# A change to a kernel

A Trainium2 kernel in raw Bass for eight cores. Each change is traced through the code before it is run; then its result is given, and at the end why.

## The inputs

From the reference program:

~~~python
D_MODEL = 2048
BATCH = 4
SEQ = 2048
DEPTH = 1
DEC_BATCH = 128
DEC_SEQ = 4
PAST_LEN = 16384
PAGE_SIZE = 128
CHUNK = 128
HEAD_DIM_A = 128
D_A = D_MODEL
H_A = D_A // HEAD_DIM_A
D_B = D_MODEL
K_CONV = 31
D_FF = 5632
EPS = 1e-6
SPLITS = (D_A, 2 * D_A, 2 * D_A + D_B, 2 * D_A + 2 * D_B, 2 * D_A + 2 * D_B + D_MODEL)
D_IN = 2 * D_A + 2 * D_B + 2 * D_MODEL
kernel_name = "hybrid_gmlp_conformer_conv_decode_step"
def setup_inputs(seed: int = 0) -> dict:
    key = jax.random.key(seed)
    ks = jax.random.split(key, 24)
    f32 = jnp.float32
    def nrm(k, shape, scale):
        return jax.random.normal(k, shape, f32) * scale
    def gain(k, shape):
        return 1.0 + 0.02 * jax.random.normal(k, shape, f32)
    L = DEPTH
    return {
        "x_prompt": nrm(ks[0], (BATCH, SEQ, D_MODEL), 1.0),
        "x_sample": nrm(ks[1], (DEC_BATCH, DEC_SEQ, D_MODEL), 1.0),
        "cache_conv": nrm(ks[2], (L, DEC_BATCH, K_CONV - 1, D_B), 0.5),
        "ffn1_norm": gain(ks[3], (L, D_MODEL)),
        "ffn1_w_gu": nrm(ks[4], (L, D_MODEL, 2 * D_FF), D_MODEL ** -0.5),
        "ffn1_w_down": nrm(ks[5], (L, D_FF, D_MODEL), D_FF ** -0.5),
        "mix_norm": gain(ks[6], (L, D_MODEL)),
        "w_in": nrm(ks[7], (L, D_MODEL, D_IN), D_MODEL ** -0.5),
        "w_s": nrm(ks[8], (L, H_A, CHUNK, CHUNK), CHUNK ** -0.5),
        "b_s": gain(ks[9], (L, H_A, CHUNK)),
        "ln_v_g": gain(ks[10], (L, D_A)),
        "ln_v_b": nrm(ks[11], (L, D_A), 0.02),
        "w_pa": nrm(ks[12], (L, D_A, D_MODEL), D_A ** -0.5),
        "w_dw": nrm(ks[13], (L, K_CONV, D_B), K_CONV ** -0.5),
        "b_dw": nrm(ks[14], (L, D_B), 0.02),
        "ln_c_g": gain(ks[15], (L, D_B)),
        "ln_c_b": nrm(ks[16], (L, D_B), 0.02),
        "w_pb": nrm(ks[17], (L, D_B, D_MODEL), D_B ** -0.5),
        "w_out": nrm(ks[18], (L, D_MODEL, D_MODEL), D_MODEL ** -0.5),
        "ffn2_norm": gain(ks[19], (L, D_MODEL)),
        "ffn2_w_gu": nrm(ks[20], (L, D_MODEL, 2 * D_FF), D_MODEL ** -0.5),
        "ffn2_w_down": nrm(ks[21], (L, D_FF, D_MODEL), D_FF ** -0.5),
        "final_norm": gain(ks[22], (D_MODEL,)),
    }
~~~

## The kernel

This version passes the check below. Parts that the changes do not touch are left out, as marked.

~~~python
import numpy as np
import concourse.bass as bass
import concourse.mybir as mybir
from concourse.bass_utils import run_bass_kernel_spmd
F32 = mybir.dt.float32
BF16 = mybir.dt.bfloat16
AF = mybir.ActivationFunctionType
ALU = mybir.AluOpType
D = 2048
KC = 16
DFF = 5632
NT = 1118
NB = 1088
EPS = 1e-6
ENGS = ["pe", "act", "dve", "pool", "sp"]
SEG_A = [(0, 364), (364, 364), (728, 390)]
SEG_B = [(0, 364), (364, 364), (728, 360)]
XOFF = [0, 23296, 46592]
PV_F1, PV_MIX, PV_F2, PV_FIN, PV_LCG, PV_LCB, PV_LVG, PV_LVB = range(8)
PV_BDW = 8 * 16
NPV = 8 * 16 + 64
NSLOT = 4
SLOT_B = 8192
SKEW = 3
OFF_PV = 0
OFF_ONES = OFF_PV + NPV * 4
OFF_EPS = OFF_ONES + 256
OFF_WST = OFF_EPS + 16
OFF_MS = OFF_WST + 4096
OFF_MSKC = OFF_MS + 2048
OFF_VST = OFF_MSKC + 64
OFF_MV = OFF_VST + 1728
OFF_RS = OFF_MV + 80
OFF_NM = OFF_RS + 48
OFF_SLOTS = 9280
assert OFF_NM + 48 <= OFF_SLOTS
OFF_A = OFF_SLOTS + NSLOT * SLOT_B
OFF_V = OFF_A
OFF_US = OFF_A + 36864
OFF_B = OFF_A + 71680
OFF_T = OFF_B + 71552
T_BYTES = 27520
ARENA_B = OFF_T + T_BYTES
class Plan:
    def __init__(self):
        self.q = {e: [] for e in ENGS}
        self.n = {e: 0 for e in ENGS}
        self.waited = {e: {} for e in ENGS}
        self.dcnt = {}
        self.needed = {e: set() for e in ENGS}
    def wait(self, eng, ev):
        if ev is None:
            return
        k, v = ev
        if self.waited[eng].get(k, 0) >= v:
            return
        self.waited[eng][k] = v
        if k in self.needed:
            self.needed[k].add(v)
        self.q[eng].append(("wait", k, v))
    def op(self, eng, fn, deps=()):
        for d in deps:
            self.wait(eng, d)
        self.n[eng] += 1
        self.q[eng].append(("op", fn, self.n[eng]))
        return (eng, self.n[eng])
    def dma(self, eng, out, in_, semkey, deps=()):
        for d in deps:
            self.wait(eng, d)
        c = self.dcnt.get(semkey, 0) + 16
        self.dcnt[semkey] = c
        self.q[eng].append(("dma", out, in_, semkey))
        return (semkey, c)
    def last(self, eng):
        return (eng, self.n[eng]) if self.n[eng] > 0 else None
class Ring:
    def __init__(self, items):
        self.items = items
        self.i = 0
        self.free = [[] for _ in items]
    def get(self):
        idx = self.i % len(self.items)
        self.i += 1
        return idx, self.items[idx], list(self.free[idx])
    def release(self, idx, events):
        self.free[idx] = [e for e in events if e is not None]
def build_program():
    nc = bass.Bass("TRN2", target_bir_lowering=False)
    def din(name, shape):
        return nc.dram_tensor(name, shape, F32, kind="ExternalInput").ap()
    def dout(name, shape):
        return nc.dram_tensor(name, shape, F32, kind="ExternalOutput").ap()
# ... lines 93 to 120 left out
    xsp = [nc.dram_tensor("xsp%d" % s, [128, KC, SEG_A[s][1]], F32, kind="Internal").ap() for s in range(3)]
    gd = nc.dram_tensor("gd", [KC, 128, 4, 280], BF16, kind="Internal").ap()
    cd = nc.dram_tensor("cd", [KC, 128, 4, 272], BF16, kind="Internal").ap()
    P = Plan()
    with nc.sbuf_tensor("arena", [128, ARENA_B // 4], F32) as arena, \
            nc.psum_tensor("ps", [128, 8, 512], F32) as ps:
        def view(off, shape, dt=F32):
            esz = 4 if dt == F32 else 2
            n = int(np.prod(shape))
            a = arena[:, off // 4:(off + n * esz) // 4]
            if dt != F32:
                a = a.bitcast(dt)
            if len(shape) == 2:
                a = a.rearrange("p (a b) -> p a b", a=shape[0])
            elif len(shape) == 3:
                a = a.rearrange("p (a b c) -> p a b c", a=shape[0], b=shape[1])
            return a
        PV = view(OFF_PV, [NPV])
        ONES = view(OFF_ONES, [128], BF16)
        EPSV = view(OFF_EPS, [4])
        WST = view(OFF_WST, [16, 128], BF16)
        MS = view(OFF_MS, [16, 64], BF16)
        MSKC = view(OFF_MSKC, [32], BF16)
        WP = view(OFF_T + 19840, [KC, 144], BF16)
        VST = view(OFF_VST, [9, 48])
        MV = view(OFF_MV, [9, 2])
        RS = view(OFF_RS, [9])
        NM = view(OFF_NM, [9])
        slots = [view(OFF_SLOTS + i * SLOT_B, [4096], BF16) for i in range(NSLOT)]
        X1 = [view(OFF_A + XOFF[s], [KC, SEG_A[s][1]]) for s in range(3)]
        X2 = [view(OFF_B + XOFF[s], [KC, SEG_B[s][1]]) for s in range(3)]
        H = view(OFF_B, [KC, NT], BF16)
        HID1 = view(OFF_B + 35776, [11, NT], BF16)
        CN = view(OFF_B + 35776, [KC, NB], BF16)
        H2 = view(OFF_US, [KC, NB], BF16)
        HID2 = view(OFF_A, [11, NB], BF16)
        V = view(OFF_V, [9, D], BF16)
        MM_ = view(OFF_V, [KC, NB], BF16)
        US = view(OFF_US, [KC, NB], BF16)
        RSTD = view(OFF_T, [1120])
        SQR = Ring([view(OFF_T + 4480 + i * 784, [392], BF16) for i in range(4)])
        TMPS = Ring([view(OFF_T + 7616 + i * 1568, [392]) for i in range(3)])
        banks = Ring([ps[:, b, :] for b in range(6)])
        stat_banks = Ring([ps[:, b, :] for b in (6, 7)])
        wring = Ring(slots)
        def mm(out, lhsT, rhs, start, stop, deps=()):
            return P.op("pe", lambda e: e.matmul(out, lhsT, rhs, start=start, stop=stop), deps)
        def act(out, in_, func, deps=(), **kw):
            return P.op("act", lambda e: e.activation(out=out, in_=in_, func=func, **kw), deps)
        def tt(out, in0, in1, op, deps=()):
            return P.op("dve", lambda e: e.tensor_tensor(out=out, in0=in0, in1=in1, op=op), deps)
        def ts(out, in0, s1, s2, op0, op1, deps=()):
            return P.op("dve", lambda e: e.tensor_scalar(out=out, in0=in0, scalar1=s1, scalar2=s2,
                                                         op0=op0, op1=op1), deps)
        def stt(out, in0, scalar, in1, op0, op1, deps=()):
            return P.op("dve", lambda e: e.scalar_tensor_tensor(out=out, in0=in0, scalar=scalar, in1=in1,
                                                                op0=op0, op1=op1), deps)
        def recip(out, in_, deps=()):
            return P.op("dve", lambda e: e.reciprocal(out=out, in_=in_), deps)
        def memset(out, val, deps=()):
            return P.op("dve", lambda e: e.memset(out, val), deps)
        def pvc(g, k):
            return PV[:, g * 16 + k:g * 16 + k + 1]
        wseq = []
# ... lines 185 to 195 left out
        wahead = []
        def wissue(after=()):
            if wseq:
                src, n = wseq.pop(0)
                idx, slot, free = wring.get()
                wahead.append((idx, slot, P.dma("pool", slot[:, 0:n], src, "w%d" % idx, deps=free + list(after))))
        def wnext():
            return wahead.pop(0)
        def wdone(idx, events):
            wring.release(idx, events)
            wissue()
        def wk(slot):
            return slot[:, 0:4096].rearrange("p (k n) -> p k n", n=256)
        e_ones = memset(ONES, 1.0)
        e_eps = memset(EPSV, EPS)
        e_mv = memset(MV, 1.0)
        x_ev = {}
        def load_tokens(s, after=()):
            for g in range(4):
                x_ev[(s, g)] = P.dma("sp", X1[s][:, 4 * g:4 * g + 4, :], xin[s][:, 4 * g:4 * g + 4, :],
                                     "x%d_%d" % (s, g), deps=after)
        load_tokens(0)
        ev_pv = P.dma("sp", PV, pv_d, "c_pv")
        def rms_steps(gidx, Xs, Hout, segs, s, xdep, out):
            x0, n = segs[s]
            st = {}
            def square(k):
                si, sq, sfree = SQR.get()
                ea = act(sq[:, 0:n], Xs[s][:, k, 0:n], AF.Square, deps=[xdep(s, k)] + sfree)
                st[k] = (si, sq, ea)
            def step(k):
                def run():
                    if k == 0:
                        bi, bk, bfree = stat_banks.get()
                        st["bank"] = (bi, bk)
                        for q in range(3):
                            square(q)
                    else:
                        bfree = []
                    if k + 3 < KC:
                        square(k + 3)
                    si, sq, ea = st[k]
                    bi, bk = st["bank"]
                    lm = mm(bk[:, 0:n], ONES, sq[:, 0:n], k == 0, k == KC - 1, deps=[ea, e_ones] + bfree)
                    SQR.release(si, [lm])
                    st["mm"] = lm
                return run
            def finish():
                bi, bk = st["bank"]
                ea = act(RSTD[:, x0:x0 + n], bk[:, 0:n], AF.Sqrt, deps=[st["mm"], e_eps], bias=EPSV[:, 0:1],
                         scale=1.0 / D)
                stat_banks.release(bi, [ea])
                er = recip(RSTD[:, x0:x0 + n], RSTD[:, x0:x0 + n], deps=[ea])
                for k in range(KC):
                    o = Hout[:, k, x0:x0 + n] if Hout is not None else Xs[s][:, k, 0:n]
                    out[(s, k)] = stt(o, Xs[s][:, k, 0:n], pvc(gidx, k), RSTD[:, x0:x0 + n], ALU.mult, ALU.mult,
                                      deps=[er, ev_pv])
            return [step(k) for k in range(KC)] + [finish]
        def run_steps(steps, n):
            for _ in range(min(n, len(steps))):
                steps.pop(0)()
        def ffn(segs, Hv, HID, Xs, hready, seg_steps, tail_steps, dn_seg, x_final, hook, first_order):
            hid = {}
            hid_free = {0: None, 1: None, 2: None}
            def unit(slot, lev, jj, s, steps):
                x0, n = segs[s]
                W = wk(slot)
                gi_, bg, gfree = banks.get()
                ui_, bu, ufree = banks.get()
                lg = lu = None
                for k in range(KC):
                    lg = mm(bg[:, 0:n], W[:, k, 0:128], Hv[:, k, x0:x0 + n], k == 0, k == KC - 1,
                            deps=[lev, hready[(s, k)]] + (gfree if k == 0 else []))
                ti, tmp, tfree = TMPS.get()
                ea = act(tmp[:, 0:n], bg[:, 0:n], AF.Silu, deps=[lg] + tfree)
                banks.release(gi_, [ea])
                run_steps(steps, 3)
                for k in range(KC):
                    lu = mm(bu[:, 0:n], W[:, k, 128:256], Hv[:, k, x0:x0 + n], k == 0, k == KC - 1,
                            deps=(ufree if k == 0 else []))
                ed = tt(HID[:, jj, x0:x0 + n], tmp[:, 0:n], bu[:, 0:n], ALU.mult, deps=[ea, lu, hid_free[s]])
                banks.release(ui_, [ed])
                TMPS.release(ti, [ed])
                hid[s] = ed
                run_steps(steps, 3)
                return lu
            def down(W, m, mi, s, lev):
                x0, n = segs[s]
                bi, bk, bfree = banks.get()
                ld = None
                for jj in range(11):
                    ld = mm(bk[:, 0:n], W[:, jj, mi * 128:(mi + 1) * 128], HID[:, jj, x0:x0 + n], jj == 0, jj == 10,
                            deps=[lev, hid[s]] + (bfree if jj == 0 else []))
                ed = stt(Xs[s][:, m, 0:n], bk[:, 0:n], 0.5, Xs[s][:, m, 0:n], ALU.mult, ALU.add, deps=[ld])
                banks.release(bi, [ed])
                hid_free[s] = ld
                return ld, ed
            for gi in range(4):
                if gi == 0:
                    held = []
                    for jj in range(SKEW):
                        if not wahead:
                            wissue(hook("w", jj))
                        held.append(wnext())
                        hook("wl", jj, held[jj][2])
                    if not wahead:
                        wissue()
                    for (s, jj) in first_order:
                        wi, slot, lev = held[jj]
                        if (s, jj) == (1, 0):
                            run_steps(seg_steps.get(1, []), 99)
                        if (s, jj) == (2, 0):
                            run_steps(seg_steps.get(2, []), 99)
                        nxt = 1 if (s, jj) in first_order[:first_order.index((1, 0))] else 2
                        lu = unit(slot, lev, jj, s, seg_steps.get(nxt, []) if s < 2 else [])
                        if s == 2:
                            wdone(wi, [lu])
                for jj in range(SKEW if gi == 0 else 0, 11):
                    wi, slot, lev = wnext()
                    lu = None
                    for s in range(3):
                        lu = unit(slot, lev, jj, s, [])
                    wdone(wi, [lu])
                nm = 8 if gi < 3 else 8 - dn_seg
                for mp in range(nm):
                    wi, slot, lev = wnext()
                    W = slot[:, 0:2816].rearrange("p (j n) -> p j n", n=256)
                    ld = None
                    for mi in range(2):
                        for s in range(3):
                            ld, ed = down(W, mp * 2 + mi, mi, s, lev)
                            if gi == 3:
                                x_final[(s, mp * 2 + mi)] = ed
                    wdone(wi, [ld])
                hook("g", gi)
                if gi == 3:
                    held = []
                    for mp in range(nm, 8):
                        held.append((mp,) + wnext())
                    for s in range(3):
                        for (mp, wi, slot, lev) in held:
                            W = slot[:, 0:2816].rearrange("p (j n) -> p j n", n=256)
                            for mi in range(2):
                                ld, ed = down(W, mp * 2 + mi, mi, s, lev)
                                x_final[(s, mp * 2 + mi)] = ed
                                if s > 0:
                                    run_steps(tail_steps[s - 1], 3)
                            if s == 2:
                                wdone(wi, [ld])
                        if s > 0:
                            run_steps(tail_steps[s - 1], 99)
                        hook("s", s)
        h1 = {}
        steps1 = {s: rms_steps(PV_F1, X1, H, SEG_A, s, lambda s_, k: x_ev[(s_, k // 4)], h1) for s in range(3)}
        x1f = {}
        hm = {}
        stepsm = {s: rms_steps(PV_MIX, X1, H, SEG_A, s, lambda s_, k: x1f[(s_, k)], hm) for s in range(3)}
        sp_ev = {}
        DN_SEG = 3
        cst = {}
        def hook1(what, i, ev=None):
            if what == "w":
                return [] if i == 0 else [x_ev[(i - 1, 3)]]
            if what == "wl" and i < 2:
                load_tokens(i + 1, [ev])
            if what == "g" and i == 0:
                o = OFF_T + 12320
                WSTT = view(o, [16, 128])
                MT = view(o + 8192, [128])
                MSK = view(o + 8704, [64])
                WCOL = view(o + 8960, [16, 4])
                g_ev = P.last("pe")
                c_ev = None
                for dst, src in ((MT, maskt_d), (MSK[0:94], masks_d), (WCOL[0:94], wcol_d),
                                 (WSTT, wst_d)):
                    c_ev = P.dma("sp", dst, src, "c1", deps=[g_ev])
                cst["ev"] = c_ev
                cst["v"] = (WSTT, MT, MSK, WCOL)
                P.dma("sp", csso_o, cache[:, 4:30, :], "o_csso")
            if what == "g" and i == 1:
                WSTT, MT, MSK, WCOL = cst["v"]
                tt(WST, WSTT, MT.unsqueeze(1).to_broadcast([128, 16, 128]), ALU.mult, deps=[cst["ev"]])
                cst["done"] = tt(MS[0:94].rearrange("p h (i s) -> p h i s", s=16),
                                 WCOL[0:94].unsqueeze(3).to_broadcast([94, 16, 4, 16]),
                                 MSK[0:94].rearrange("p (i s) -> p i s", s=16).unsqueeze(1)
                                 .to_broadcast([94, 16, 4, 16]), ALU.mult)
            if what == "g" and i == 2:
                P.dma("pool", MSKC, mskc_d, "c_wp", deps=[cst["done"]])
                cst["wp"] = P.dma("pool", WP, wp_d, "c_wp")
            if what == "g" and i == 3:
                m1 = 16 - 2 * DN_SEG
                for s in range(3):
                    sp_ev[(s, 0)] = P.dma("sp", xsp[s][:, 0:m1, :], X1[s][:, 0:m1, :], "xsa%d" % s,
                                          deps=[x1f[(s, m1 - 1)]])
            if what == "s":
                m1 = 16 - 2 * DN_SEG
                sp_ev[(i, 1)] = P.dma("sp", xsp[i][:, m1:16, :], X1[i][:, m1:16, :], "xsb%d" % i,
                                      deps=[x1f[(i, 15)]])
            return []
        run_steps(steps1[0], 99)
        ffn(SEG_A, H, HID1, X1, h1, {1: steps1[1], 2: steps1[2]}, stepsm, DN_SEG, x1f, hook1,
            [(0, 0), (0, 1), (1, 0), (1, 1), (0, 2), (1, 2), (2, 0), (2, 1), (2, 2)])
        o = OFF_US
        WD = []
        for _i in range(2):
            WD.append(view(o, [4, 9, 128], BF16)); o += 9216
        CNPR = Ring([view(o + i * 2176, [4, 272], BF16) for i in range(2)]); o += 4352
        GS = [view(o + i * 1024, [4, 8, 16], BF16) for i in range(3)]; o += 3072
        GPB = [view(o + i * 2240, [4, 280], BF16) for i in range(3)]; o += 6720
        assert o <= OFF_US + 34816
        TSR = Ring([view(OFF_T + 7616 + i * 1568, [392]) for i in range(3)])
        GP = [view(OFF_T + 12320 + i * 2240, [4, 280], BF16) for i in range(3)]
        GTF = [view(OFF_T + 19040 + i * 376, [94]) for i in range(2)]
# ... lines 409 to 418 left out
        gw = {}
        cn_ev = {}
        x1_dead = []
        def glu_unit(c, slot, lev, s, steps):
            x0, n = SEG_A[s]
            W = wk(slot)
            bbi, bb, bbfree = banks.get()
            ai, ba, afree = banks.get()
            lb = la = None
            for k in range(KC):
                lb = mm(bb[:, 0:n], W[:, k, 128:256], H[:, k, x0:x0 + n], k == 0, k == KC - 1,
                        deps=[lev, hm[(s, k)]] + (bbfree if k == 0 else []))
            ti, tsg, tfree = TSR.get()
            ea = act(tsg[:, 0:n], bb[:, 0:n], AF.Sigmoid, deps=[lb] + tfree)
            banks.release(bbi, [ea])
            run_steps(steps, 3)
            for k in range(KC):
                la = mm(ba[:, 0:n], W[:, k, 0:128], H[:, k, x0:x0 + n], k == 0, k == KC - 1,
                        deps=(afree if k == 0 else []))
            G = GP[c % 3]
            np_ = n if s < 2 else 296
            q0 = 8 + x0 // 4
            eg = tt(G[:, :, q0:q0 + np_ // 4], tsg[:, 0:np_].rearrange("p (q r) -> p r q", r=4),
                    ba[:, 0:np_].rearrange("p (q r) -> p r q", r=4), ALU.mult, deps=[ea, la] + gp_free[c % 3])
            if s == 2:
                tt(G[:, :, 264:280], tsg[:, 296:360].rearrange("p (r s) -> p r s", s=16),
                   ba[:, 296:360].rearrange("p (r s) -> p r s", s=16), ALU.mult)
                tt(G[:, 2:4, 0:1], tsg[:, 360:362].rearrange("p (r s) -> p r s", s=1),
                   ba[:, 360:362].rearrange("p (r s) -> p r s", s=1), ALU.mult)
                tt(G[:, :, 1:8], tsg[:, 362:390].rearrange("p (q r) -> p r q", r=4),
                   ba[:, 362:390].rearrange("p (q r) -> p r q", r=4), ALU.mult)
                eg = tt(GTF[c % 2], tsg[:, 266:360], ba[:, 266:360], ALU.mult, deps=gtf_free[c % 2])
                gl[c] = eg
            banks.release(ai, [eg])
            TSR.release(ti, [eg])
            run_steps(steps, 3)
            return la
        def glu_out(c):
            ev = P.dma("sp", gd[c], GP[c % 3], "gw%d" % (c % 3), deps=[gl[c]])
            gp_free[c % 3] = [ev]
            od = P.dma("sp", cst_o[:, c, :], GTF[c % 2], "o_cst%d" % (c % 2))
            gtf_free[c % 2] = [od]
            gw[c] = ev
        def glu_in():
            c = len(sh)
            if c not in gw or (c >= 3 and c - 3 not in cn_ev):
                return
            r = None
            for j in range(4):
                r = P.dma("sp", GPB[c % 3][32 * j:32 * j + 32], gd[c].rearrange("(g c) j n -> j c g n", g=4)[j],
                          "gr%d" % (c % 3), deps=[gw[c]] + gpb_free[c % 3] + x1_dead)
            sh[c] = r
        def conv_weights(c):
            wp = WP[:, c]
            e = None
            for h in range(2):
                e = tt(WD[c % 2][:, 2 * h:2 * h + 2].rearrange("p g b (i c) -> p (g b i) c", c=32),
                       MSKC.unsqueeze(1).to_broadcast([128, 72, 32]),
                       wp[:, 72 * h:72 * h + 72].unsqueeze(2).to_broadcast([128, 72, 32]), ALU.mult,
                       deps=[cst["wp"]] + wd_free[c % 2] + x1_dead)
            return e
        def conv_cache(c):
            return P.dma("pool", GS[c % 3], cachep[:, c].rearrange("p g (q s) -> p g q s", s=16), "gs%d" % (c % 3),
                         deps=gs_free[c % 3] + x1_dead)
# ... lines 483 to 511 left out
        for s in range(3):
            for c in range(SKEW):
                wi, slot, lev = held[c]
                la = glu_unit(c, slot, lev, s, stepsm[2])
                if s == 2:
                    wdone(wi, [la])
                    if c == 0:
                        x1_dead = [hm[(0, 15)], hm[(1, 15)], hm[(2, 15)]] + list(sp_ev.values())
                    glu_out(c)
                    glu_in()
            if s == 0:
                run_steps(stepsm[2], 99)
        for c in range(3):
            cg[c] = conv_cache(c)
        cw[0] = conv_weights(0)
        cw[1] = conv_weights(1)
        order = {3: [0], 4: [1, 2], 5: [3, 4]}
        for c in range(SKEW, KC):
            wi, slot, lev = wnext()
            la = None
            for s in range(3):
                la = glu_unit(c, slot, lev, s, [])
            wdone(wi, [la])
            glu_out(c)
            glu_in()
# ... lines 537 to 544 left out
        MEAN = view(OFF_T, [NB])
        RSC = view(OFF_T + 4352, [NB])
        SQC = Ring([view(OFF_T + 8704 + i * 768, [384], BF16) for i in range(6)])
        TBR = Ring([view(OFF_US + i * 4352, [NB]) for i in range(8)])
        TBR.free = [[wd_free[0][0], wd_free[1][0]] + [cn_ev[c] for c in range(KC)] for _ in range(8)]
        BSB = view(OFF_T + 19328, [D])
        bs_ev = P.dma("sp", BSB, bsr_d.to_broadcast([128, D]), "bs", deps=gp_free[0] + gp_free[1] + gp_free[2]
                      + gtf_free[0] + gtf_free[1] + [cw[KC - 1]])
        def rowsum(q):
            def run():
                rbi, rbk, rbfree = banks.get()
                erw = mm(rbk[:, 0:512], ONES, WST[:, 4 * q:4 * q + 4, :].rearrange("p a b -> p (a b)"), True, True,
                         deps=rbfree + [cst["done"]])
                for hh in range(4):
                    h = 4 * q + hh
                    e = stt(BSB[:, h * 128:(h + 1) * 128], rbk[:, hh * 128:(hh + 1) * 128], pvc(PV_LVB, h),
                            BSB[:, h * 128:(h + 1) * 128], ALU.mult, ALU.add, deps=[erw, bs_ev])
                banks.release(rbi, [e])
            return run
        t_dead = [gl[KC - 1], hm[(2, 15)]]
        lnst = {}
        def ln_square(s, k):
            x0, n = SEG_B[s]
            si, sq, sfree = SQC.get()
            ea = act(sq[:, 0:n], CN[:, k, x0:x0 + n], AF.Square, deps=[cn_ev[k]] + t_dead + sfree)
            lnst[(s, k)] = (si, sq, ea)
# ... lines 571 to 596 left out
        def ln_root():
            e4 = act(RSC, RSC, AF.Sqrt, deps=[lnst["e3"], e_eps], bias=EPSV[:, 0:1], scale=1.0)
            lnst["e5"] = recip(RSC, RSC, deps=[e4])
        def nothing():
            pass
        pend = []
        cn_fin = {}
        def ln_apply(k):
            def run():
                ti, tb, tfree = TBR.get()
                e6 = tt(tb, CN[:, k, :], MEAN, ALU.subtract, deps=[lnst["e5"]] + tfree)
                e7 = tt(tb, tb, RSC, ALU.mult, deps=[e6])
                pend.append((k, ti, tb, e7))
            return run
        def ln_silu(ks):
            def run():
                for (kk, tj, tbb, e) in [p_ for p_ in pend if p_[0] in ks]:
                    act(CN[:, kk, 0:1024].rearrange("p (q r) -> p r q", r=4),
                        tbb.rearrange("p (r n) -> p r n", n=272)[:, :, 0:256], AF.Silu, deps=[e],
                        scale=pvc(PV_LCG, kk), bias=pvc(PV_LCB, kk))
                    e9 = act(CN[:, kk, 1024:1088].rearrange("p (r s) -> p r s", s=16),
                             tbb.rearrange("p (r n) -> p r n", n=272)[:, :, 256:272], AF.Silu, deps=[e],
                             scale=pvc(PV_LCG, kk), bias=pvc(PV_LCB, kk))
                    TBR.release(tj, [e9])
                    cn_fin[kk] = e9
            return run
# ... lines 623 to 634 left out
        def v_stat(t, rows, nb, eg):
            e = P.op("dve", lambda e, t=t, rows=rows, nb=nb: e.bn_stats(
                out=VST[0:rows, t, nb * 6:nb * 6 + 6], in_=V[0:rows, t, nb * 256:(nb + 1) * 256]), deps=[eg])
            if nb == 7:
                st_ev[t] = P.op("dve", lambda e, t=t, rows=rows: e.bn_aggr(out=MV[0:rows, t, :],
                                                                           in_=VST[0:rows, t, :]),
                                deps=[e, e_mv])
        for nb in range(8):
            wi, slot, lev = wnext()
            W = wk(slot)
            lm = None
            for (t, rows, hc) in vt:
# ... lines 647 to 650 left out
                eg = act(V[0:rows, t, nb * 256:(nb + 1) * 256], bk[0:rows, 0:256], AF.Gelu_apprx_tanh,
                         deps=[lm] + v_wait)
                banks.release(bi, [eg])
                v_stats.append((t, rows, nb, eg))
# ... lines 655 to 670 left out
        VT = [view(OFF_US + 6272 + i * 8192, [D]) for i in range(2)]
        LNG = view(OFF_US + 6272 + 16384, [D])
        LNB = [view(OFF_US + 6272 + 24576, [992]), view(OFF_T + 12800, [1056])]
# ... lines 674 to 683 left out
        def v_out(vtile, rows, out, e_in, key):
            e1 = tt(vtile[0:rows], vtile[0:rows], LNG[0:rows], ALU.mult, deps=[e_in, ln_ev])
            tt(vtile[0:rows, 0:992], vtile[0:rows, 0:992], LNB[0][0:rows], ALU.add, deps=[e1])
            e2 = tt(vtile[0:rows, 992:2048], vtile[0:rows, 992:2048], LNB[1][0:rows], ALU.add, deps=[e1])
            return P.dma("sp", out, vtile[0:rows], key, deps=[e2])
# ... lines 689 to 695 left out
        us_after = []
        def u_unit(c, W, ci, s, lev):
            x0, n = SEG_B[s]
            bi, bk, bfree = banks.get()
            lm = None
            for k in range(KC):
                lm = mm(bk[:, 0:n], W[:, k, ci * 128:(ci + 1) * 128], H[:, k, x0:x0 + n], k == 0, k == KC - 1,
                        deps=[lev] + (bfree if k == 0 else []))
            u_ev[c] = act(U32[c % 2][:, x0:x0 + n], bk[:, 0:n], AF.Gelu_apprx_tanh, deps=[lm] + u_free[c % 2])
            banks.release(bi, [u_ev[c]])
            return lm
# ... lines 707 to 734 left out
        for cp_ in range(8):
            wi, slot, lev = wnext()
            W = wk(slot)
# ... lines 738 to 751 left out
        SAR = Ring([view(OFF_T + i * 1472, [364]) for i in range(2)])
        SBR = Ring([view(OFF_T + 2944 + i * 1472, [364]) for i in range(2)])
        TAR = Ring([(view(OFF_T + 5888 + i * 2944, [364]), view(OFF_T + 7360 + i * 2944, [364])) for i in range(2)])
# ... lines 755 to 796 left out
        for mg in range(4):
            for s in range(3):
                rl[(s, mg)] = P.dma("sp", X2[s][:, 4 * mg:4 * mg + 4, :],
                                    xsp[s][:, 4 * mg:4 * mg + 4, 0:SEG_B[s][1]], "xr%d_%d" % (s, mg),
                                    deps=[lya, lyb, lgb, sp_ev[(s, 0)], sp_ev[(s, 1)]])
        x2f = {}
        h2 = {}
        steps2 = {s: rms_steps(PV_F2, X2, H2, SEG_B, s, lambda s_, k: x2f[(s_, k)], h2) for s in range(3)}
        def out_unit(W, mi, m, s, lev):
            x0, n = SEG_B[s]
            bi, bk, bfree = banks.get()
            lm = None
            for k in range(KC):
                lm = mm(bk[:, 0:n], W[:, k, mi * 128:(mi + 1) * 128], MM_[:, k, x0:x0 + n], k == 0, k == KC - 1,
                        deps=[lev, m_ev] + (bfree if k == 0 else []))
            x2f[(s, m)] = tt(X2[s][:, m, :], bk[:, 0:n], X2[s][:, m, :], ALU.add, deps=[lm, rl[(s, m // 4)]])
            banks.release(bi, [x2f[(s, m)]])
            return lm
        OUT_SEG = 3
        for mp in range(8 - OUT_SEG):
            wi, slot, lev = wnext()
            lm = None
            for mi in range(2):
                for s in range(3):
                    lm = out_unit(wk(slot), mi, mp * 2 + mi, s, lev)
            wdone(wi, [lm])
        held = [(mp,) + wnext() for mp in range(8 - OUT_SEG, 8)]
        for s in range(3):
            for (mp, wi, slot, lev) in held:
                for mi in range(2):
                    lm = out_unit(wk(slot), mi, mp * 2 + mi, s, lev)
                    if s > 0:
                        run_steps(steps2[s - 1], 3)
                if s == 2:
                    wdone(wi, [lm])
            if s > 0:
                run_steps(steps2[s - 1], 99)
        x3f = {}
        yf = {}
        stepsf = {s: rms_steps(PV_FIN, X2, None, SEG_B, s, lambda s_, k: x3f[(s_, k)], yf) for s in range(3)}
        def hook2(what, i, ev=None):
            return []
        ffn(SEG_B, H2, HID2, X2, h2, {1: steps2[2]}, stepsf, 3, x3f, hook2,
            [(s, jj) for s in range(3) for jj in range(SKEW)])
        run_steps(stepsf[2], 99)
        for s in range(3):
            x0, n = SEG_B[s]
            for g in range(4):
                P.dma("sp", y_o[:, 4 * g:4 * g + 4, x0:x0 + n], X2[s][:, 4 * g:4 * g + 4, :], "o_y",
# ... lines 846 to 850 left out
        with contextlib.ExitStack() as stack:
            esem = {e: stack.enter_context(nc.semaphore("s_" + e)) for e in ("pe", "act", "dve", "pool")}
            dsem = {k: stack.enter_context(nc.semaphore("d_" + k)) for k in dkeys}
# ... lines 854 to 875 left out
            def _(e):
                emit("pe", e)
            @block.scalar
            def _(e):
                emit("act", e)
            @block.vector
            def _(e):
                emit("dve", e)
            @block.gpsimd
            def _(e):
                emit("pool", e)
            @block.sync
            def _(e):
                emit("sp", e)
    return nc
_CACHE = {}
def _consts():
    jj = np.arange(128)
    maskt = (jj[:, None] <= jj[None, :]).astype(np.float32)
    p = np.arange(64)
    pj, ps_ = p // 16, p % 16
    masks = np.zeros((94, 64), np.float32)
    masks[0:64] = ((ps_[:, None] == ps_[None, :]) & (pj[:, None] <= pj[None, :])).astype(np.float32)
    mskc = np.tile(np.eye(32, dtype=np.float32), (4, 1))
    return maskt, masks, mskc
def _pack_cols(ws, tiles):
    out = np.empty((len(tiles), 128, 4096), np.float32)
    for t, ranges in enumerate(tiles):
        blk = np.concatenate([ws[a][:, c0:c0 + n] for (a, c0, n) in ranges], axis=1)
        out[t] = blk.reshape(16, 128, 256).transpose(1, 0, 2).reshape(128, 4096)
    return out
def _pack_down(w):
    out = np.empty((32, 128, 2816), np.float32)
    for g in range(4):
        for mp in range(8):
            blk = w[g * 1408:(g + 1) * 1408, mp * 256:(mp + 1) * 256]
            out[g * 8 + mp] = blk.reshape(11, 128, 256).transpose(1, 0, 2).reshape(128, 2816)
    return out
def _pack_taps(wd):
    wp = np.zeros((4, 32, KC, 4, 9, 4), np.float32)
    w = wd.reshape(31, KC, 4, 32)
    for j in range(4):
        for b in range(9):
            for i in range(4):
                k = 4 * b + j - i - 2
                if 0 <= k <= 30:
                    wp[j, :, :, :, b, i] = w[k].transpose(2, 0, 1)
    return wp.reshape(128, KC, 144)
def _pack_cache(cc):
    out = np.zeros((4, 32, KC, 4, 8, 16), np.float32)
    c = cc.reshape(16, 30, KC, 4, 32)
    for j in range(4):
        for q in range(8):
            rr = 4 * q + j - 2
            if rr >= 0:
                out[j, :, :, :, q, :] = c[:, rr].transpose(3, 1, 2, 0)
    return out.reshape(128, KC, 4, 128)
def kernel(x_prompt, x_sample, cache_conv, ffn1_norm, ffn1_w_gu, ffn1_w_down, mix_norm,
# ... lines 934 to 936 left out
    A = lambda a: np.ascontiguousarray(np.asarray(a, dtype=f32))
# ... lines 938 to 946 left out
    pv[:, PV_BDW:] = np.tile(A(b_dw[0]).reshape(64, 32).T, (4, 1))
# ... lines 948 to 969 left out
        b, hf = c // 2, c % 2
# ... lines 971 to 977 left out
        for s, (x0, n) in enumerate(SEG_A):
# ... lines 979 to 984 left out
    R = res.results
# ... lines 986 to 992 left out
        b, hf = c // 2, c % 2
# ... lines 994 to 1006 left out
~~~

## The check

Each version is built for the chip and then run in the instruction-level simulator with its race detector on. The run must end, and the outputs must be finite and agree with the reference within bounds. A version can fail by a data race, a semaphore race, a deadlock, NaN or inf, wrong values, a read of memory that it has not written, or a refusal by the build. The simulator fills memory that was never written with NaN and refuses most reads of bytes that still belong to an earlier tile. The race detector takes semaphore waits and drains, with what follows from them, as order. Queue order serves between TensorE's matmuls and transposes, except in the row-tile case below; on another engine it does not order a compute instruction's write after an earlier compute instruction's read, whatever the distance. It also counts as data races, when nothing orders them, two engines on one PSUM bank and 32-partition quadrant, reads included; two matmuls from different row tiles of one tiling mode into one bank and quadrant; and two Pool instructions in which different Q7 cores both read or both write the same 16 partitions, the cores being counted from each operand's start partition. A wait on an engine's compute instruction covers its earlier compute instructions. Most reads of SBUF or PSUM bytes last written under another tensor's name are refused, padding included.

## Change 1, to the kernel above

~~~diff
--- before.py
+++ after.py
@@ -160,6 +160,7 @@
         RSTD = view(OFF_T, [1120])
         SQR = Ring([view(OFF_T + 4480 + i * 784, [392], BF16) for i in range(4)])
         TMPS = Ring([view(OFF_T + 7616 + i * 1568, [392]) for i in range(3)])
+        ACC = [view(OFF_T + 12320, [392]), view(OFF_T + 13888, [392]), view(OFF_T + 24448, [392])]
         banks = Ring([ps[:, b, :] for b in range(6)])
         stat_banks = Ring([ps[:, b, :] for b in (6, 7)])
         wring = Ring(slots)
@@ -216,7 +217,23 @@
                                      "x%d_%d" % (s, g), deps=after)
         load_tokens(0)
         ev_pv = P.dma("sp", PV, pv_d, "c_pv")
-        def rms_steps(gidx, Xs, Hout, segs, s, xdep, out):
+        load_tokens(1, [x_ev[(0, 3)]])
+        def warm(n):
+            bi, bk, bfree = banks.get()
+            lm = None
+            for i in range(n):
+                lm = mm(bk[:, 0:128], ONES, ONES, True, True, deps=[e_ones] + (bfree if i == 0 else []))
+            banks.release(bi, [lm])
+        def norm_rows(gidx, Xs, Hout, x0, n, s, bank, lm, out):
+            bi, bk = bank
+            ea = act(RSTD[:, x0:x0 + n], bk[:, 0:n], AF.Sqrt, deps=[lm, e_eps], bias=EPSV[:, 0:1], scale=1.0 / D)
+            stat_banks.release(bi, [ea])
+            er = recip(RSTD[:, x0:x0 + n], RSTD[:, x0:x0 + n], deps=[ea])
+            for k in range(KC):
+                o = Hout[:, k, x0:x0 + n] if Hout is not None else Xs[s][:, k, 0:n]
+                out[(s, k)] = stt(o, Xs[s][:, k, 0:n], pvc(gidx, k), RSTD[:, x0:x0 + n], ALU.mult, ALU.mult,
+                                  deps=[er, ev_pv])
+        def rms_steps(gidx, Xs, Hout, segs, s, xdep, out, nwarm):
             x0, n = segs[s]
             st = {}
             def square(k):
@@ -236,48 +253,86 @@
                         square(k + 3)
                     si, sq, ea = st[k]
                     bi, bk = st["bank"]
+                    if nwarm:
+                        warm(nwarm)
                     lm = mm(bk[:, 0:n], ONES, sq[:, 0:n], k == 0, k == KC - 1, deps=[ea, e_ones] + bfree)
                     SQR.release(si, [lm])
                     st["mm"] = lm
                 return run
             def finish():
-                bi, bk = st["bank"]
-                ea = act(RSTD[:, x0:x0 + n], bk[:, 0:n], AF.Sqrt, deps=[st["mm"], e_eps], bias=EPSV[:, 0:1],
-                         scale=1.0 / D)
-                stat_banks.release(bi, [ea])
-                er = recip(RSTD[:, x0:x0 + n], RSTD[:, x0:x0 + n], deps=[ea])
-                for k in range(KC):
-                    o = Hout[:, k, x0:x0 + n] if Hout is not None else Xs[s][:, k, 0:n]
-                    out[(s, k)] = stt(o, Xs[s][:, k, 0:n], pvc(gidx, k), RSTD[:, x0:x0 + n], ALU.mult, ALU.mult,
-                                      deps=[er, ev_pv])
+                norm_rows(gidx, Xs, Hout, x0, n, s, st["bank"], st["mm"], out)
             return [step(k) for k in range(KC)] + [finish]
+        class RowNorm:
+            def __init__(self, gidx, Xs, Hout, segs, s, out):
+                self.a = (gidx, Xs, Hout, s, out)
+                self.x0, self.n = segs[s]
+                self.acc = ACC[s][:, 0:self.n]
+                self.sqs = []
+                self.ev = None
+            def square(self, k, dep):
+                Xs, s = self.a[1], self.a[3]
+                si, sq, sfree = SQR.get()
+                ea = act(sq[:, 0:self.n], Xs[s][:, k, 0:self.n], AF.Square, deps=[dep] + sfree)
+                self.sqs.append((si, sq[:, 0:self.n], ea))
+            def add(self):
+                (si, sq, ea) = self.sqs.pop(0)
+                if self.ev is None:
+                    self.ev = ts(self.acc, sq, 1.0, 0.0, ALU.mult, ALU.add, deps=[ea])
+                else:
+                    self.ev = tt(self.acc, self.acc, sq, ALU.add, deps=[ea, self.ev])
+                SQR.release(si, [self.ev])
+            def row(self, k, dep):
+                if self.sqs:
+                    self.add()
+                self.square(k, dep)
+            def split(self):
+                n = self.n
+                hi_, hi, hf = SQR.get()
+                lo_, lo, lf = SQR.get()
+                e1 = ts(hi[:, 0:n], self.acc, 1.0, 0.0, ALU.mult, ALU.add, deps=[self.ev] + hf)
+                e2 = tt(lo[:, 0:n], self.acc, hi[:, 0:n], ALU.subtract, deps=[e1] + lf)
+                bi, bk, bfree = stat_banks.get()
+                l1 = mm(bk[:, 0:n], ONES, hi[:, 0:n], True, False, deps=[e1, e_ones] + bfree)
+                l2 = mm(bk[:, 0:n], ONES, lo[:, 0:n], False, False, deps=[e2])
+                SQR.release(hi_, [l1])
+                SQR.release(lo_, [l2])
+                self.bank = (bi, bk)
+            def finish(self):
+                gidx, Xs, Hout, s, out = self.a
+                si, sq, ea = self.sqs.pop(0)
+                lm = mm(self.bank[1][:, 0:self.n], ONES, sq, False, True, deps=[ea])
+                SQR.release(si, [lm])
+                norm_rows(gidx, Xs, Hout, self.x0, self.n, s, self.bank, lm, out)
         def run_steps(steps, n):
             for _ in range(min(n, len(steps))):
                 steps.pop(0)()
-        def ffn(segs, Hv, HID, Xs, hready, seg_steps, tail_steps, dn_seg, x_final, hook, first_order):
+        def ffn(segs, Hv, HID, Xs, hready, prep, norms, dn_seg, x_final, hook, first_order):
             hid = {}
             hid_free = {0: None, 1: None, 2: None}
-            def unit(slot, lev, jj, s, steps):
+            def unit(slot, lev, jj, s, paced=False, mid=None):
                 x0, n = segs[s]
                 W = wk(slot)
                 gi_, bg, gfree = banks.get()
                 ui_, bu, ufree = banks.get()
                 lg = lu = None
-                for k in range(KC):
-                    lg = mm(bg[:, 0:n], W[:, k, 0:128], Hv[:, k, x0:x0 + n], k == 0, k == KC - 1,
-                            deps=[lev, hready[(s, k)]] + (gfree if k == 0 else []))
                 ti, tmp, tfree = TMPS.get()
-                ea = act(tmp[:, 0:n], bg[:, 0:n], AF.Silu, deps=[lg] + tfree)
-                banks.release(gi_, [ea])
-                run_steps(steps, 3)
-                for k in range(KC):
-                    lu = mm(bu[:, 0:n], W[:, k, 128:256], Hv[:, k, x0:x0 + n], k == 0, k == KC - 1,
-                            deps=(ufree if k == 0 else []))
+                for h in range(1 if paced else 2):
+                    for k in range(KC):
+                        if paced or h == 0:
+                            lg = mm(bg[:, 0:n], W[:, k, 0:128], Hv[:, k, x0:x0 + n], k == 0, k == KC - 1,
+                                    deps=[lev, hready[(s, k)]] + (gfree if k == 0 else []))
+                        if paced or h == 1:
+                            lu = mm(bu[:, 0:n], W[:, k, 128:256], Hv[:, k, x0:x0 + n], k == 0, k == KC - 1,
+                                    deps=(ufree if k == 0 else []))
+                    if h == 0:
+                        ea = act(tmp[:, 0:n], bg[:, 0:n], AF.Silu, deps=[lg] + tfree)
+                        banks.release(gi_, [ea])
+                        if mid:
+                            mid()
                 ed = tt(HID[:, jj, x0:x0 + n], tmp[:, 0:n], bu[:, 0:n], ALU.mult, deps=[ea, lu, hid_free[s]])
                 banks.release(ui_, [ed])
                 TMPS.release(ti, [ed])
                 hid[s] = ed
-                run_steps(steps, 3)
                 return lu
             def down(W, m, mi, s, lev):
                 x0, n = segs[s]
@@ -299,22 +354,20 @@
                         held.append(wnext())
                         hook("wl", jj, held[jj][2])
                     if not wahead:
-                        wissue()
+                        wissue(hook("w4", 0))
                     for (s, jj) in first_order:
                         wi, slot, lev = held[jj]
-                        if (s, jj) == (1, 0):
-                            run_steps(seg_steps.get(1, []), 99)
-                        if (s, jj) == (2, 0):
-                            run_steps(seg_steps.get(2, []), 99)
-                        nxt = 1 if (s, jj) in first_order[:first_order.index((1, 0))] else 2
-                        lu = unit(slot, lev, jj, s, seg_steps.get(nxt, []) if s < 2 else [])
+                        before, mid = prep.get((s, jj), (None, None))
+                        if before:
+                            before()
+                        lu = unit(slot, lev, jj, s, jj == 0, mid)
                         if s == 2:
                             wdone(wi, [lu])
                 for jj in range(SKEW if gi == 0 else 0, 11):
                     wi, slot, lev = wnext()
                     lu = None
                     for s in range(3):
-                        lu = unit(slot, lev, jj, s, [])
+                        lu = unit(slot, lev, jj, s)
                     wdone(wi, [lu])
                 nm = 8 if gi < 3 else 8 - dn_seg
                 for mp in range(nm):
@@ -326,6 +379,7 @@
                             ld, ed = down(W, mp * 2 + mi, mi, s, lev)
                             if gi == 3:
                                 x_final[(s, mp * 2 + mi)] = ed
+                                norms[s].row(mp * 2 + mi, ed)
                     wdone(wi, [ld])
                 hook("g", gi)
                 if gi == 3:
@@ -336,28 +390,37 @@
                         for (mp, wi, slot, lev) in held:
                             W = slot[:, 0:2816].rearrange("p (j n) -> p j n", n=256)
                             for mi in range(2):
-                                ld, ed = down(W, mp * 2 + mi, mi, s, lev)
-                                x_final[(s, mp * 2 + mi)] = ed
-                                if s > 0:
-                                    run_steps(tail_steps[s - 1], 3)
+                                m = mp * 2 + mi
+                                if m == 15:
+                                    norms[s].add()
+                                    norms[s].split()
+                                ld, ed = down(W, m, mi, s, lev)
+                                x_final[(s, m)] = ed
+                                if m == 15:
+                                    norms[s].square(m, ed)
+                                else:
+                                    norms[s].row(m, ed)
+                                if s > 0 and m == 10:
+                                    norms[s - 1].finish()
                             if s == 2:
                                 wdone(wi, [ld])
-                        if s > 0:
-                            run_steps(tail_steps[s - 1], 99)
                         hook("s", s)
         h1 = {}
-        steps1 = {s: rms_steps(PV_F1, X1, H, SEG_A, s, lambda s_, k: x_ev[(s_, k // 4)], h1) for s in range(3)}
+        steps1 = {s: rms_steps(PV_F1, X1, H, SEG_A, s, lambda s_, k: x_ev[(s_, k // 4)], h1, 5 if s == 0 else 0)
+                  for s in range(3)}
         x1f = {}
         hm = {}
-        stepsm = {s: rms_steps(PV_MIX, X1, H, SEG_A, s, lambda s_, k: x1f[(s_, k)], hm) for s in range(3)}
+        normm = [RowNorm(PV_MIX, X1, H, SEG_A, s, hm) for s in range(3)]
         sp_ev = {}
         DN_SEG = 3
         cst = {}
         def hook1(what, i, ev=None):
             if what == "w":
-                return [] if i == 0 else [x_ev[(i - 1, 3)]]
-            if what == "wl" and i < 2:
-                load_tokens(i + 1, [ev])
+                return [x_ev[((0, 1), (1, 1), (1, 3))[i]]]
+            if what == "w4":
+                return [x_ev[(2, 1)]]
+            if what == "wl" and i == 1:
+                load_tokens(2, [ev])
             if what == "g" and i == 0:
                 o = OFF_T + 12320
                 WSTT = view(o, [16, 128])
@@ -393,8 +456,12 @@
                                       deps=[x1f[(i, 15)]])
             return []
         run_steps(steps1[0], 99)
-        ffn(SEG_A, H, HID1, X1, h1, {1: steps1[1], 2: steps1[2]}, stepsm, DN_SEG, x1f, hook1,
-            [(0, 0), (0, 1), (1, 0), (1, 1), (0, 2), (1, 2), (2, 0), (2, 1), (2, 2)])
+        warm(30)
+        ffn(SEG_A, H, HID1, X1, h1,
+            {(1, 0): (lambda: run_steps(steps1[1], 99), None),
+             (1, 2): (None, lambda: run_steps(steps1[2], 99))},
+            normm, DN_SEG, x1f, hook1,
+            [(0, 0), (1, 0), (0, 1), (1, 1), (0, 2), (1, 2), (2, 0), (2, 1), (2, 2)])
         o = OFF_US
         WD = []
         for _i in range(2):
@@ -419,7 +486,7 @@
         gw = {}
         cn_ev = {}
         x1_dead = []
-        def glu_unit(c, slot, lev, s, steps):
+        def glu_unit(c, slot, lev, s):
             x0, n = SEG_A[s]
             W = wk(slot)
             bbi, bb, bbfree = banks.get()
@@ -431,7 +498,6 @@
             ti, tsg, tfree = TSR.get()
             ea = act(tsg[:, 0:n], bb[:, 0:n], AF.Sigmoid, deps=[lb] + tfree)
             banks.release(bbi, [ea])
-            run_steps(steps, 3)
             for k in range(KC):
                 la = mm(ba[:, 0:n], W[:, k, 0:128], H[:, k, x0:x0 + n], k == 0, k == KC - 1,
                         deps=(afree if k == 0 else []))
@@ -451,7 +517,6 @@
                 gl[c] = eg
             banks.release(ai, [eg])
             TSR.release(ti, [eg])
-            run_steps(steps, 3)
             return la
         def glu_out(c):
             ev = P.dma("sp", gd[c], GP[c % 3], "gw%d" % (c % 3), deps=[gl[c]])
@@ -512,15 +577,15 @@
         for s in range(3):
             for c in range(SKEW):
                 wi, slot, lev = held[c]
-                la = glu_unit(c, slot, lev, s, stepsm[2])
+                if (s, c) == (0, 1):
+                    normm[2].finish()
+                la = glu_unit(c, slot, lev, s)
                 if s == 2:
                     wdone(wi, [la])
                     if c == 0:
                         x1_dead = [hm[(0, 15)], hm[(1, 15)], hm[(2, 15)]] + list(sp_ev.values())
                     glu_out(c)
                     glu_in()
-            if s == 0:
-                run_steps(stepsm[2], 99)
         for c in range(3):
             cg[c] = conv_cache(c)
         cw[0] = conv_weights(0)
@@ -530,7 +595,7 @@
             wi, slot, lev = wnext()
             la = None
             for s in range(3):
-                la = glu_unit(c, slot, lev, s, [])
+                la = glu_unit(c, slot, lev, s)
             wdone(wi, [la])
             glu_out(c)
             glu_in()
@@ -801,7 +866,7 @@
                                     deps=[lya, lyb, lgb, sp_ev[(s, 0)], sp_ev[(s, 1)]])
         x2f = {}
         h2 = {}
-        steps2 = {s: rms_steps(PV_F2, X2, H2, SEG_B, s, lambda s_, k: x2f[(s_, k)], h2) for s in range(3)}
+        norm2 = [RowNorm(PV_F2, X2, H2, SEG_B, s, h2) for s in range(3)]
         def out_unit(W, mi, m, s, lev):
             x0, n = SEG_B[s]
             bi, bk, bfree = banks.get()
@@ -819,26 +884,33 @@
             for mi in range(2):
                 for s in range(3):
                     lm = out_unit(wk(slot), mi, mp * 2 + mi, s, lev)
+                    norm2[s].row(mp * 2 + mi, x2f[(s, mp * 2 + mi)])
             wdone(wi, [lm])
         held = [(mp,) + wnext() for mp in range(8 - OUT_SEG, 8)]
         for s in range(3):
             for (mp, wi, slot, lev) in held:
                 for mi in range(2):
-                    lm = out_unit(wk(slot), mi, mp * 2 + mi, s, lev)
-                    if s > 0:
-                        run_steps(steps2[s - 1], 3)
+                    m = mp * 2 + mi
+                    if m == 15:
+                        norm2[s].add()
+                        norm2[s].split()
+                    lm = out_unit(wk(slot), mi, m, s, lev)
+                    if m == 15:
+                        norm2[s].square(m, x2f[(s, m)])
+                    else:
+                        norm2[s].row(m, x2f[(s, m)])
+                    if s > 0 and m == 10:
+                        norm2[s - 1].finish()
                 if s == 2:
                     wdone(wi, [lm])
-            if s > 0:
-                run_steps(steps2[s - 1], 99)
         x3f = {}
         yf = {}
-        stepsf = {s: rms_steps(PV_FIN, X2, None, SEG_B, s, lambda s_, k: x3f[(s_, k)], yf) for s in range(3)}
+        normf = [RowNorm(PV_FIN, X2, None, SEG_B, s, yf) for s in range(3)]
         def hook2(what, i, ev=None):
             return []
-        ffn(SEG_B, H2, HID2, X2, h2, {1: steps2[2]}, stepsf, 3, x3f, hook2,
+        ffn(SEG_B, H2, HID2, X2, h2, {(0, 1): (norm2[2].finish, None)}, normf, 3, x3f, hook2,
             [(s, jj) for s in range(3) for jj in range(SKEW)])
-        run_steps(stepsf[2], 99)
+        normf[2].finish()
         for s in range(3):
             x0, n = SEG_B[s]
             for g in range(4):
~~~

### Trace

1. The diff, hunk by hunk.
 - ACC: three fp32 [392] views at OFF_T+12320, +13888 and +24448.
 - Start: `load_tokens(1, ...)` moves to the front, and `warm` adds matmuls on `banks`.
 - `norm_rows` is factored out, and `rms_steps` gains `nwarm`.
 - `RowNorm` is new. It uses SQR (4 slots), ACC and `stat_banks`.
 - `unit` may interleave its two chains, and `prep` replaces the segment steps.
 - `ffn`: `norms[s].row`, `add`, `split`, `square` and `finish` enter the down phase of gi 3.
 - `hook1`: new load pacing with "w", "w4" and "wl". First order changes.
 - `glu_unit` loses `steps`, and `normm[2].finish()` runs before (0,1).
 - The output projection uses `norm2`. ffn2 uses `norm2[2].finish` and `normf`.

2. ACC space. Each view takes 1568 bytes, and n=390 needs 1560. The ranges are 12320..13888, 13888..15456 and 24448..26016, below T_BYTES 27520. TMPS ends at 12320 and WP at 19840+4608=24448. WSTT (12320..20512) was read on DVE at g 1. Does the first ACC write race with that read? The write waits for an ACT Square, which waited for a later DVE `ed`, and a wait covers an engine's earlier instructions. Ordered.

3. ACC against GP[0], GP[1]. The last ACC reads are `e1` and `e2` in `split`. PE `l2` waits for `e2`, later PE work follows, and the first `eg` waits for `la`. That closes it for the `eg` writes.

4. Loads and weights. SP: x0, pv, x1 after x_ev(0,3). Pool: w0 after x_ev(0,1), w1 after x_ev(1,1). SP: x2 after w1. Pool: w2 after x_ev(1,3), w3 after x_ev(2,1). Every awaited event is queued earlier and no cycle appears. Each x key carries one DMA, so each wait to 16 has one meaning.

5. `warm` writes 128 columns of a `banks` bank with start and stop True; ONES is bf16 and awaited through `e_ones`. No reader exists, and the next user starts with k == 0. The Trainium skill's PSUM page says that such a start clears the bits over the bank, so the old sums cannot leak. The chains in banks 6 and 7 are untouched.

6. `unit` paced: for k=0..15, `lg` goes to `bg` and `lu` to `bu`, two different banks. Silu waits for the last `lg`, and `ed` waits for `ea` and `lu`. Unpaced, h=0 does gate and h=1 does up. Segment 1's H is ready before (1,0), and segment 2's comes from `mid` of (1,2), before (2,0). Sound.

7. SQR in the main part of gi 3. `get` takes `self.i % 4` and copies whatever `free` holds, without checking that the slot was released. steps1 makes 3 x 16 = 48 gets, so relative get 0 is slot 0. m=0: norms 0,1,2 take slots 0,1,2. m=1: norm 0 releases 0 and takes 3; norm 1 releases 1 and takes 0; norm 2 releases 2 and takes 1. m=9, the last: gets 27, 28, 29 give slots 3, 0, 1 to norms 0, 1, 2. In this interleaved part each get meets a released slot.

8. The tail, s=0. Norms 1 and 2 still hold the m=9 squares in slots 0 and 1. Are these added before norm 0 goes round the ring? Between the parts only `hook("g", gi)` and `wnext` run, so no `add`.
 - m=10: release 3, get 30 gives slot 2.
 - m=11: get 31 gives slot 3.
 - m=12: get 32 gives slot 0, still held by norm 1.
 - m=13: get 33 gives slot 1, still held by norm 2.
 - m=14: get 34 gives slot 2.
 - m=15: `split` takes 3 for `hi` and 0 for `lo`, and `square` takes 1.
 Slot 0 now holds segment 0's `lo` where norm 1 expects its m=9 square.

9. s=1, m=10: `norms[1].row` calls `add`, which reads slot 0. Is it ordered after `e2`, which wrote `lo`? The preceding `ed` waited for PE `ld`, after `l2`, which waited for `e2`. Ordered, but the sum takes in the wrong tile. The rest of s=1: gets 38..42 give 2,3,0,1,2, `split` takes 3 and 0, and `square(15)` is get 45, slot 1. In between, `norms[0].finish()` read slot 1 on PE and released it; norm 2 still points there.

10. s=2, m=10. Is the DVE read of slot 1 ordered against the ACT write of get 45? The write is `act(sq[:, 0:self.n], ... AF.Square, deps=[dep] + sfree)`, waiting for x1f(1,15). The read is `tt(self.acc, self.acc, sq, ALU.add, deps=[ea, self.ev])`, where `ea` is get 29's Square, long past. DVE's newest direct ACT wait is for get 42, taken by `add` before the split of norm 1. The indirect path is `ed` waiting for `ld`; those matmuls wait for weights, `hid[2]` and a bank freed by a DVE `ed`. The matmul that waits for get 45 is in `norms[1].finish()`, called after `norms[2].row(10)`. No edge joins the write and the read of bytes OFF_T+5264.. (slot 1), so this is a race on different engines, and the add would be of norm 1's row 15 or older bytes.

11. The same pattern recurs in the output projection with `norm2` and in ffn2 with `normf`: ten interleaved rows, then six rows segment by segment on the same four slots.

12. Stat banks: `split(0)` takes one and `split(1)` the other, and `finish` of norm 0 has released the first before `split(2)`. The group is hi (start), lo, then the last row (stop), alone in its bank. No fault here.

13. In-place `normf` writes of X2: `er` follows the ACT Sqrt, which covers the earlier Squares that read X2. Closed. The left-out conv and spatial lines do not bear on step 10.

14. Weighing. The slot reuse breaks ownership in the first mixer norm: norm 1 sums a wrong tile, and norm 2's read is unordered against the ACT write into the same slot. The missing edge is there on every schedule, so the race detector should report it during simulation, ahead of any output comparison, where the value error would show. The forecast is a data race on the SQR slot, with wrong values as the second candidate.

Verdict before the run: it fails with a data race (chance of passing: 4 in 100).

### Result

The version failed with a data race.

~~~text
RaceCondition: Single-core race (core 0)
READ(arena) without proper synchronization with prior op WRITE(arena) which is Activation instruction #226, but this READ is only synchronized with Activation instructions through #225.
Prior Instruction I-24054 : ACT Activation out=[dt.bfloat16@arena_set+95272:[[106400, 128], [1, 364]]] in=[dt.float32@arena_set+21796:[[53200, 128], [1, 364]], 0, 1, 0] func=ActivationFunctionType.Square  update:S[s_act]++1
Current Instruction I-26566 : DVE TensorTensor out=[dt.float32@arena_set+52432:[[53200, 128], [1, 390]]] in=[dt.float32@arena_set+52432:[[53200, 128], [1, 390]], dt.bfloat16@arena_set+95272:[[106400, 128], [1, 390]]] op=AluOpType.add 
~~~

## Trying a fix

Steps 8 and 10 found it. Element 95272 is byte `OFF_T` + 5264, SQR slot 1. Prior I-24054 squares `X1[1]` row 15 (21796) into it; current I-26566 adds it to `ACC[2]` (52432). Norms 1 and 2 must add their row-9 squares before the tail.

~~~diff
--- before.py
+++ after.py
@@ -387,4 +387,6 @@
                     for mp in range(nm, 8):
                         held.append((mp,) + wnext())
+                    for nrm in norms:
+                        nrm.add()
                     for s in range(3):
                         for (mp, wi, slot, lev) in held:
@@ -888,4 +890,6 @@
             wdone(wi, [lm])
         held = [(mp,) + wnext() for mp in range(8 - OUT_SEG, 8)]
+        for nrm in norm2:
+            nrm.add()
         for s in range(3):
             for (mp, wi, slot, lev) in held:
~~~

After the three adds no square is pending. Each segment then makes eight gets, and only its last slot stays held; `finish` frees it after one get of the next segment, three gets before that slot returns. The same holds from any ring offset, so all three norms are covered. `row(10)` finds `sqs` empty and skips its add. No space or bank is added. What remains is a second fault hidden by the first, likely in reuse of the T region near left-out lines. Chance of passing: 85 in 100.

The patched version passed the check.

The run showed no race and no value out of bounds in the simulator, so the second fault that the try named in the T region did not appear; the patched version was not run on a chip. The patch cures the fault, and the `norm2` loop was not tested alone. "must add ... before the tail" is too strong: before gets 32 and 33 is enough, and norm 0 needed no early add. "after one get of the next segment" fails for segment 2, which has none. DVE now waits for the row-9 squares before row 10's `stt` or `tt`. A release check in `Ring.get` would guard other rings.

## Why change 1 failed

`RowNorm.row` keeps each square until the next row, and `Ring.get` hands out slots without asking whether they were released. The rule that decides the case, from the check and the message, is that a cross-engine read needs a semaphore path from the write. Before the change, `step` released each square's slot with its matmul in step order, so no slot came round before its reader was queued. A chip would be harmed too: by the code, the sum loses its own m=9 square even if the timing is lucky, and the Trainium skill's architecture page says that engines synchronize only through semaphores.

The trace in hindsight. Steps 7, 8 and 10 decided it, and their slot counts hold. Step 9's second fault, segment 1 adding segment 0's `lo` from slot 0, follows from the printed code but was not run separately. The patched version does not have it, because all pending m=9 squares are added before row 10. Step 11's recurrence with `norm2` and `normf` is removed by the same two loops, the one in `ffn` serving `normf`. The passing run reports nothing against the ACC placement, load pacing, `warm`, paced units and stat banks of steps 2 to 6 and 12.

To carry over. When a change holds a ring slot past the next request and the ring's `get` does not check for release, count the gets between each tile's write and its last read, especially where an interleaved loop turns into a segment-by-segment one.
